# A change to a kernel

A Trainium2 kernel in Tile for eight cores. Each change is traced through the code before it is run; then its result is given, and at the end why.

## The inputs

From the reference program:

~~~python
D_MODEL = 1024
BATCH = 1
SEQ = 2048
DEPTH = 1
N_MIXERS = 3
NORM_EPS = 1e-6
NEG_INF = -1e30
RWKV_HEAD_DIM = 64
RWKV_HEADS = D_MODEL // RWKV_HEAD_DIM
DECAY_LORA = 64
ICLR_LORA = 64
VALUE_LORA = 32
GATE_LORA = 128
RWKV_GN_EPS = 64e-5
N_RWKV_LAYERS = len(range(0, DEPTH, N_MIXERS))
N_VRES = N_RWKV_LAYERS - 1
NSA_HEADS = 16
NSA_KV_GROUPS = 2
NSA_HEAD_DIM = D_MODEL // NSA_HEADS
CMP_BLOCK = 32
CMP_STRIDE = 16
CMP_HIDDEN = 256
SLC_BLOCK = 64
SLC_TOPK = 16
WINDOW = 512
Q_BLOCK = 128
FORCE_BONUS = 1e4
NSA_IN_DIM = NSA_HEADS * NSA_HEAD_DIM + 6 * NSA_KV_GROUPS * NSA_HEAD_DIM + 3 * NSA_HEADS
N_NSA_LAYERS = len(range(1, DEPTH, N_MIXERS))
GLA_HEADS = 4
GLA_KEY_DIM = D_MODEL // 2
GLA_VAL_DIM = D_MODEL
GLA_GATE_LORA = 16
GLA_TAU = 16.0
GLA_CHUNK = 64
GLA_NORM_EPS = 1e-5
GLA_IN_DIM = 2 * GLA_KEY_DIM + 2 * GLA_VAL_DIM + GLA_GATE_LORA
N_GLA_LAYERS = len(range(2, DEPTH, N_MIXERS))
D_FF = 2816
FFN_CONV = 3
~~~

The reference program's inputs, by name, type and shape, before any split over the cores:

~~~text
x: bfloat16 [1, 2048, 1024]
norm_g: bfloat16 [1, 4, 1024]
ffn_w_in: bfloat16 [1, 1024, 5632]
ffn_conv_w: bfloat16 [1, 3, 2816]
ffn_conv_b: bfloat16 [1, 2816]
ffn_w_out: bfloat16 [1, 2816, 1024]
rwkv_mu: bfloat16 [1, 6, 1024]
rwkv_w_rkv: bfloat16 [1, 3, 1024, 1024]
rwkv_w0: bfloat16 [1, 1024]
rwkv_w1: bfloat16 [1, 1024, 64]
rwkv_w2: bfloat16 [1, 64, 1024]
rwkv_a0: bfloat16 [1, 1024]
rwkv_a1: bfloat16 [1, 1024, 64]
rwkv_a2: bfloat16 [1, 64, 1024]
rwkv_g1: bfloat16 [1, 1024, 128]
rwkv_g2: bfloat16 [1, 128, 1024]
rwkv_k_k: bfloat16 [1, 1024]
rwkv_k_a: bfloat16 [1, 1024]
rwkv_r_k: bfloat16 [1, 16, 64]
rwkv_ln_w: bfloat16 [1, 1024]
rwkv_ln_b: bfloat16 [1, 1024]
rwkv_w_o: bfloat16 [1, 1024, 1024]
rwkv_v0: bfloat16 [0, 1024]
rwkv_v1: bfloat16 [0, 1024, 32]
rwkv_v2: bfloat16 [0, 32, 1024]
nsa_w_in: bfloat16 [0, 1024, 1840]
nsa_cmp_w1: bfloat16 [0, 2, 2048, 256]
nsa_cmp_b1: bfloat16 [0, 2, 256]
nsa_cmp_w2: bfloat16 [0, 2, 256, 64]
nsa_cmp_pe: bfloat16 [0, 2, 32, 64]
nsa_w_o: bfloat16 [0, 1024, 1024]
gla_w_in: bfloat16 [0, 1024, 3088]
gla_a_up: bfloat16 [0, 16, 512]
gla_a_bias: bfloat16 [0, 512]
gla_norm_w: bfloat16 [0, 256]
gla_w_o: bfloat16 [0, 1024, 1024]
~~~

## The kernel

This version passes the check below. Parts that the changes do not touch are left out, as marked.

~~~python
import math
import numpy as np
import ml_dtypes
import concourse.bass as bass
from concourse import mybir
from concourse.kernels.custom_comms.mesh import tile_mesh_allgather_device, tile_mesh_alltoall_device
BF = mybir.dt.bfloat16
F32 = mybir.dt.float32
AF = mybir.ActivationFunctionType
OP = mybir.AluOpType
AX = mybir.AxisListType
GROUPS = [list(range(8))]
D = 1024
NF = 22
EPS = 1e-6
EM = math.exp(-0.5)
def input_shard_spec():
    return {}
def _consts():
    cols = {}
    mats = []
    pos = 0
    def add(name, m):
        nonlocal pos
        m = np.asarray(m, np.float32)
        assert m.shape[0] == 128
        cols[name] = (pos, pos + m.shape[1])
        pos += m.shape[1]
        mats.append(m)
# ... lines 30 to 67 left out
def kernel(tc, ins, outs):
    nc = tc.nc
    A, T = nc.scalar, nc.tensor
# ... lines 71 to 81 left out
    def fsz(ap):
        n = 1
        for d in ap.shape[1:]:
            n *= d
        return n
    def act(o, i, f, bias=0.0, scale=1.0, **kw):
        cost["act"] += 0.1 + fsz(o) / 1200.0 + (0.09 if not isinstance(scale, float) else 0)
        return A.activation(o, i, f, bias=bias, scale=scale, **kw)
    class Eng:
        def __init__(self, e, name, base, per):
            self.e, self.name, self.base, self.per = e, name, base, per
        def __getattr__(self, n):
            f = getattr(self.e, n)
            def g(o, *a, **kw):
                cost[self.name] += self.base + fsz(o) * self.per
                return f(o, *a, **kw)
            return g
    V = Eng(nc.vector, "dve", 0.08, 0.0009)
    P = Eng(nc.gpsimd, "pool", 0.1, 0.0018)
    def mm(o, l, r, start=True, stop=True):
        c = max(0.03, fsz(r) / 2100.0)
        if fsz(l) <= 64 and l.shape[0] <= 64:
            c *= 0.55
        cost["pe"] += c
        return T.matmul(o, l, r, start=start, stop=stop, skip_group_check=True)
    class Sched:
        def __init__(self):
            self.streams, self.done = [], {}
            self.t = 0.0
            self.free = {"act": 0.0, "dve": 0.0, "pool": 0.0}
        def add(self, name, prio, gen, deps=()):
            self.streams.append([prio, name, gen, tuple(deps), 0.0])
        def run(self):
            while self.streams:
                best = None
                for st in self.streams:
                    if any(d not in self.done for d in st[3]):
                        continue
                    rdy = max([st[4]] + [self.done[d] for d in st[3]])
                    late = max(0.0, rdy - self.t)
                    key = (0 if late <= 0.05 else late, st[0])
                    if best is None or key < best[0]:
                        best = (key, st, rdy)
                _, st, rdy = best
                for k in cost:
                    cost[k] = 0.0
                self.t = max(self.t, rdy)
                try:
                    lat = next(st[2]) or 0.0
                    fin = False
                except StopIteration:
                    lat, fin = 0.0, True
                self.t += cost["pe"]
                r = self.t + 0.2
                for k in self.free:
                    if cost[k]:
                        self.free[k] = max(self.free[k], r) + cost[k]
                        r = max(r, self.free[k])
                st[4] = r + 0.15 + lat
                if fin:
                    self.done[st[1]] = st[4]
                    self.streams.remove(st)
    with tc.sbuf_pool(name="keep", bufs=1) as keep:
        cst = keep.tile([128, cnp.shape[1]], BF, name="cst")
        C = {k: cst[:, a:b] for k, (a, b) in ccols.items()}
        i64 = C["xinit"][:, 0:64]
        xt = keep.tile([128, 2, D], BF, name="xt")
        xh = keep.tile([1, D], BF, name="xh", tag="kxh")
        rtab = keep.tile([128, 9], F32, name="rtab")
        prow = keep.tile([96, 128], BF, name="prow")
        crow = keep.tile([88, 128], BF, name="crow")
        par = keep.tile([128, 96], F32, name="par")
        cpar = keep.tile([128, 88], F32, name="cpar")
        kas = keep.tile([128, 2, 8], F32, name="kas")
        ha0 = keep.tile([128, 8], F32, name="ha0")
        wl = keep.tile([128, 8, 256], BF, name="wl", tag="kwl")
        w2 = keep.tile([65, D], BF, name="w2", tag="kw2")
        a2 = keep.tile([128, D], BF, name="a2", tag="ka2")
        g2 = keep.tile([128, D], BF, name="g2")
        rhrk = keep.tile([128, 8, 2], BF, name="rhrk")
        small = keep.tile([128, 64], F32, name="small")
        epsn = keep.tile([128, 4], F32, name="epsn")
        x = ins["x"]
        S = nc.sync
        S.dma_start(out=xt[:], in_=x[0, bass.ds(pid * 256, 256), :].rearrange("(t p) d -> p t d", p=128))
        S.dma_start(out=cst[:], in_=cdram[:, :])
        S.dma_start(out=prow[0:48], in_=ins["rwkv_mu"][0].rearrange("c (k p) -> (c k) p", p=128))
        S.dma_start(out=prow[80:88], in_=ins["norm_g"][0, 0].rearrange("(k p) -> k p", p=128))
        S.dma_start(out=xh[:], in_=x[0, bass.ds((pid * 256 + 2047) % 2048, 1), :])
        S.dma_start(out=rtab[:], in_=tdram[bass.ds(pid, 1), :, :].rearrange("o p f -> (o p) f"))
        for n, nm in ((48, "rwkv_k_k"), (56, "rwkv_k_a"), (64, "rwkv_a0")):
            S.dma_start(out=prow[n:n + 8], in_=ins[nm][0].rearrange("(k p) -> k p", p=128))
        S.dma_start(out=prow[72:80], in_=ins["rwkv_r_k"][0].rearrange("(k h) n -> k (h n)", h=2))
        S.dma_start(out=prow[88:96], in_=ins["norm_g"][0, 2].rearrange("(k p) -> k p", p=128))
        S.dma_start(out=wl[:, :, 0:64], in_=ins["rwkv_w1"][0].rearrange("(k p) n -> p k n", p=128))
        S.dma_start(out=wl[:, :, 64:128], in_=ins["rwkv_a1"][0].rearrange("(k p) n -> p k n", p=128))
        S.dma_start(out=wl[:, :, 128:256], in_=ins["rwkv_g1"][0].rearrange("(k p) n -> p k n", p=128))
        S.dma_start(out=w2[0:64], in_=ins["rwkv_w2"][0])
        S.dma_start(out=w2[64:65], in_=ins["rwkv_w0"][0:1, :])
        S.dma_start(out=a2[64:128], in_=ins["rwkv_a2"][0])
# ... lines 182 to 187 left out
        wrr = wpool.tile([128, 8, D], BF, name="wrr")
        wrk_ = wpool.tile([128, 8, D], BF, name="wrk_")
        wv = keep.tile([128, 8, D], BF, name="wv", tag="wvo")
# ... lines 191 to 195 left out
        S.dma_start(out=g2[:], in_=ins["rwkv_g2"][0])
        S.dma_start(out=crow[0:66], in_=ins["ffn_conv_w"][0].rearrange("s (f p) -> (s f) p", p=128))
        S.dma_start(out=crow[66:88], in_=ins["ffn_conv_b"][0].rearrange("(f p) -> f p", p=128))
        wos = ins["rwkv_w_o"][0].rearrange("(k p) n -> p k n", p=128)
        wis = ins["ffn_w_in"][0].rearrange("(k p) (j n) -> p k j n", p=128, j=2)
        p1ctx = tc.sbuf_pool(name="ph1", bufs=1)
        p1 = p1ctx.__enter__()
        psctx = tc.psum_pool(name="ps", bufs=2)
        ps = psctx.__enter__()
        def bank(tag, dt=F32):
            tag = "X" if tag == "X" else "bk"
            return ps.tile([128, 512 if dt == F32 else 1024], dt, name=tag, tag=tag, bufs=2 if tag == "X" else 6)
        b16 = p1.tile([128, 4, 2048], BF, name="b16", tag="b16")
        b12 = p1.tile([128, 6144], BF, name="b12", tag="b12")
# ... lines 210 to 217 left out
        xmv = p1.tile([128, 8, 256], BF, name="xmv", tag="Qq")
        xmr = p1.tile([128, 8, 256], BF, name="xmr")
        xmk = p1.tile([128, 8, 256], BF, name="xmk")
        V.memset(small[:], 1.0)
        act(small[0:1, 60:61], small[0:1, 61:62], AF.Exp)
        MU, KK, KA, A0, RK, G0, G2 = 0, 48, 56, 64, 72, 80, 88
        def mu(c, k=None):
            return par[:, MU + c * 8:MU + c * 8 + 8] if k is None else par[:, MU + c * 8 + k:MU + c * 8 + k + 1]
# ... lines 226 to 232 left out
        rh = p1.tile([1, 1], BF, name="rh")
        dg = p1.tile([128, 2, 128], BF, name="dg")
        pt = bank("sc", BF)
# ... lines 236 to 238 left out
            V.tensor_scalar(dg[:, t], C["ident"], small[:, 8 + t:9 + t], None, OP.mult)
# ... lines 240 to 273 left out
        def sw(ap, k8=True):
            return ap.rearrange("p k (t s n) -> p k t s n", t=2, s=2)
# ... lines 276 to 286 left out
        sched = Sched()
        hw = p1.tile([65, 256], BF, name="hw")
        haT = p1.tile([128, 256], BF, name="haT")
        sigw = p1.tile([128, 2, D], BF, name="sigw")
        tha = p1.tile([128, 8, 256], BF, name="tha")
        sg = p1.tile([128, 256], BF, name="sg")
        sgt = p1.tile([128, 256], BF, name="sgt")
# ... lines 294 to 309 left out
        def genLora():
            for t in range(2):
                for hf in range(2):
                    zp = bank("L")
                    mm(zp[:], hw[:, t * 128:t * 128 + 128], w2[:, hf * 512:hf * 512 + 512])
                    sl = sigw[:, t, hf * 512:hf * 512 + 512]
                    act(sl, zp[:], AF.Tanh, scale=0.5)
                    V.tensor_scalar(sl, sl, 0.5, 0.5, OP.mult, OP.add)
                    yield
            for p2 in range(4):
                zp = bank("inv")
                for i in range(2):
                    p = 2 * p2 + i
                    mm(zp[:, i * 256:i * 256 + 256], a2[64:128, p * 128:p * 128 + 128], haT[64:128])
                for i in range(2):
                    p = 2 * p2 + i
                    act(tha[:, p], zp[:, i * 256:i * 256 + 256], AF.Tanh, scale=0.5, bias=ha0[:, p:p + 1])
                yield
        pwctx = tc.sbuf_pool(name="pw", bufs=2, side="right")
        pw = pwctx.__enter__()
        KPS, KKB = {}, {}
        rsT = pw.tile([16, 256], BF, name="rsT", bufs=1)
        def newton(y, x, tmp):
            V.tensor_scalar(y.bitcast(mybir.dt.int32), x.bitcast(mybir.dt.int32), -0.5, 1597463007.0, OP.mult, OP.add)
            for _ in range(3):
                V.tensor_tensor(tmp, y, y, OP.mult)
                V.tensor_tensor(tmp, tmp, x, OP.mult)
                V.tensor_scalar(tmp, tmp, -0.5, 1.5, OP.mult, OP.add)
                V.tensor_tensor(y, y, tmp, OP.mult)
        def genK():
            ssb = ps.tile([128, 512], F32, name="X", tag="X", bufs=2)
            ssv = ssb[:, 0:32].rearrange("p (t h) -> p t h", t=2)
            sqs = {}
            def ssmm(p):
                for t in range(2):
                    mm(ssv[:, t, 2 * p:2 * p + 2], sqs[p][:, t * 128:t * 128 + 128], C["hones"])
            for p in range(8):
                kpj = bank("pj")
                for k in range(8):
                    mm(kpj[:, 0:256], wr[1][:, k, p * 128:p * 128 + 128], xmk[:, k], k == 0, k == 7)
                kkb = pw.tile([128, 256], BF, name="kkb", bufs=8)
                KKB[p] = kkb
                act(kkb[:], kpj[:, 0:256], AF.Identity, scale=par[:, KK + p:KK + p + 1])
                kf = pw.tile([128, 256], BF, name="kf", tag="kkn")
                P.tensor_scalar(kf[:], tha[:, p], kas[:, 0, p:p + 1], kas[:, 1, p:p + 1], OP.mult, OP.add)
                kp = pw.tile([128, 4, 64], BF, name="kp", bufs=8)
                KPS[p] = kp
                V.tensor_tensor(kp[:].rearrange("p c n -> p (c n)"), kpj[:, 0:256], kf[:], OP.mult)
                sq = pw.tile([128, 256], BF, name="sq", tag="sq")
                P.tensor_tensor(sq[:], kkb[:], kkb[:], OP.mult)
                sqs[p] = sq
                yield
                if p:
                    ssmm(p - 1)
            yield
            ssmm(7)
            nt = pw.tile([128, 3, 32], F32, name="nt", bufs=1)
            V.tensor_scalar(nt[:, 0], ssb[:, 0:32], 1e-24, None, OP.max)
            newton(nt[:, 1], nt[:, 0], nt[:, 2])
            rst = pw.tile([128, 2, 16], BF, name="rst", bufs=1)
            V.tensor_copy(rst[:].rearrange("p t h -> p (t h)"), nt[:, 1])
            yield
            tp = bank("sc", BF)
            for t in range(2):
                T.transpose(tp[0:16, t * 128:t * 128 + 128], rst[:, t], C["ident"])
            V.tensor_copy(rsT[:], tp[0:16, 0:256])
        vu = p1.tile([128, 2, D], BF, name="vu")
        HV = p1.tile([128, 4, 16, 64], BF, name="HV")
        vmean = p1.tile([128, 2, 16], F32, name="vmean")
# ... lines 379 to 395 left out
        lts = p1.tile([128, 8, 2, 4, 128], BF, name="lts", tag="b16")
        QX = p1.tile([128, 6144], BF, name="QX", tag="b12")
        Qt = QX[:, 0:2048].rearrange("p (q c n) -> p q c n", q=8, c=4)
        Xh = QX[:, 2048:5120].rearrange("p (q c n) -> p q c n", q=8, c=3)
        pay = p1.tile([128, 8, 128], BF, name="pay")
        PC = p1.tile([128, 8, 4], F32, name="PC")
        bon = p1.tile([128, 2, 16], F32, name="bon")
        AR, BKT, RH = {}, {}, {}
        def genA(p):
# ... lines 405 to 411 left out
            PR = pw.tile([128, 4, 65], BF, name="PR")
            PB = pw.tile([128, 4, 65], BF, name="PB")
# ... lines 414 to 416 left out
            rs = pw.tile([128, 4, 64], BF, name="rs")
# ... lines 418 to 420 left out
            kkn = pw.tile([128, 4, 64], BF, name="kkn", tag="kkn")
            V.tensor_tensor(kkn[:].rearrange("p c n -> p (c n)"), bcp[:, 0:256], KKB[p][:], OP.mult)
            na = pw.tile([128, 256], BF, name="na")
# ... lines 424 to 427 left out
            ar = pw.tile([128, 2, 4, 64], BF, name="ar", bufs=6)
            AR[p] = ar
            bk = pw.tile([128, 2, 4, 64], BF, name="bk")
            V.tensor_tensor(ar[:, 0], kkn[:], PR[:, :, 0:64], OP.mult)
            V.tensor_tensor(ar[:, 1], rs[:], PR[:, :, 1:65], OP.mult)
            def v4(ap):
                return ap.rearrange("p (t s) n -> p t s n", t=2)
# ... lines 435 to 438 left out
            rb = pw.tile([128, 256], BF, name="rb", tag="sq")
# ... lines 440 to 442 left out
            for h in range(2):
                L = bank("L")
# ... lines 445 to 458 left out
            bkt = pw.tile([128, 4, 128], BF, name="bkt", bufs=6)
# ... lines 460 to 473 left out
            rh0 = pw.tile([128, 2, 2, 128], BF, name="rh0", bufs=6)
            RH[p] = rh0
            act(rh0[:].rearrange("p t j n -> p (t j n)"), rp[:], AF.Copy)
        def units(g):
            for i in range(2):
                for h in range(2):
                    for t in range(2):
                        for e in range(2):
                            yield 2 * g + i, h, 2 * t + e, slice(e * 64, e * 64 + 64), (i * 2 + h) * 2 + t
        def genB(g):
            def ibank():
                b = bank("inv")
                return b, b[:].rearrange("p (u n) -> p u n", u=8)
            def bc(nm):
                return C[nm].unsqueeze(1).broadcast_to([128, 8, 64])
            Tn = pw.tile([128, 8, 64], BF, name="Tn", bufs=4)
            Tt = pw.tile([128, 8, 64], BF, name="Tt", bufs=4)
# ... lines 491 to 498 left out
            for lv in (2, 4, 8, 16, 32):
# ... lines 500 to 503 left out
                Ym = pw.tile([128, 8, 64], BF, name="Ym", bufs=2)
                V.tensor_tensor(Ym[:], bv, bc(f"m{lv}"), OP.mult)
                yield
                Tt2 = pw.tile([128, 8, 64], BF, name="Tt", bufs=4)
# ... lines 508 to 511 left out
                if lv != 32:
                    Tn2 = pw.tile([128, 8, 64], BF, name="Tn", bufs=4)
# ... lines 514 to 520 left out
            GS, NTS = {}, {}
            for i in range(2):
# ... lines 523 to 531 left out
                Gs = pw.tile([128, 2, 128], BF, name="Gs", bufs=4)
# ... lines 533 to 538 left out
            for i in range(2):
# ... lines 540 to 556 left out
                NT = pw.tile([128, 4, 64], BF, name="NT", bufs=4)
# ... lines 558 to 562 left out
            XV = {}
            for i in range(2):
                p = 2 * g + i
                Gs, bkt = GS[i], BKT[p]
                X = bank("X")
# ... lines 568 to 596 left out
        with tc.manual_schedule(engines={mybir.EngineType.PE, mybir.EngineType.Activation, mybir.EngineType.DVE, mybir.EngineType.Pool}):
# ... lines 598 to 606 left out
            sched.run()
        wo = keep.tile([128, 8, D], BF, name="wo", tag="wvo")
        for q in range(4):
            S.dma_start(out=wo[:, 2 * q:2 * q + 2, :], in_=wos[:, 2 * q:2 * q + 2, :])
        lnw = keep.tile([128, D], BF, name="lnw")
        lnb = keep.tile([128, D], BF, name="lnb", tag="kw2")
        rg1 = keep.tile([128, D], BF, name="rg1", tag="ka2")
        rg3 = keep.tile([128, D], BF, name="rg3", tag="kxh")
        S.dma_start(out=lnw[:], in_=ins["rwkv_ln_w"][0:1, :].broadcast_to([128, D]))
        S.dma_start(out=lnb[:], in_=ins["rwkv_ln_b"][0:1, :].broadcast_to([128, D]))
        S.dma_start(out=rg1[:], in_=ins["norm_g"][0, 1:2, :].broadcast_to([128, D]))
        S.dma_start(out=rg3[:], in_=ins["norm_g"][0, 3:4, :].broadcast_to([128, D]))
        pwctx.__exit__(None, None, None)
        w2pool_ctx.__exit__(None, None, None)
        wictx = tc.sbuf_pool(name="wi", bufs=1, side="right", reuse_waits="tile")
        wip = wictx.__enter__()
        FQ = [(0, 6), (6, 12), (12, 17), (17, 22)]
        wiq = []
        def load_wi(pool, q, gate=None):
            f0, f1 = FQ[q]
            n = (f1 - f0) * 128
            w = pool.tile([128, 8, 2, n], BF, name=f"wi{q}")
            wiq.append(w)
            if gate is not None:
                V.tensor_copy(w[0:1, 0:8:2, :, 0], gate.rearrange("o (a b) -> o a b", b=2))
            for k in range(0, 8, 2):
                for j in range(2):
                    S.dma_start(out=w[:, k:k + 2, j], in_=wis[:, k:k + 2, j, f0 * 128:f1 * 128])
        payin = p1.tile([128, 8, 128], BF, name="payin")
        tile_mesh_alltoall_device(tc, payin[:], pay[:], replica_groups=GROUPS)
        So = p1.tile([128, 8, 64], BF, name="So")
        V.memset(So[:, 0], 0.0)
        V.tensor_copy(So[:, 1], payin[:, 0, 64:128])
        for r in range(1, 7):
            sp = bank("sc")
            for h in range(2):
                hs = slice(h * 64, h * 64 + 64)
                mm(sp[hs, 0:64], payin[hs, r, 0:64], So[hs, r])
            V.tensor_tensor(So[:, r + 1], sp[:, 0:64], payin[:, r, 64:128], OP.add)
        Sin = p1.tile([128, 8, 64], BF, name="Sin")
        tile_mesh_alltoall_device(tc, Sin[:], So[:], replica_groups=GROUPS)
        Qq = p1.tile([128, 8, 4, 64], BF, name="Qq", tag="Qq")
        for p in range(8):
            qp = bank("sc")
            qv = qp[:, 0:192].rearrange("p (c n) -> p c n", c=3)
            for c in range(1, 4):
                for h in range(2):
                    hs = slice(h * 64, h * 64 + 64)
                    mm(qv[hs, c - 1], Xh[hs, p, c - 1, 0:64], Qt[hs, p, c])
            V.tensor_scalar(Qq[:, p, 1:4], qv, PC[:, p, 0:1], None, OP.mult)
            P.tensor_scalar(Qq[:, p, 0], Qt[:, p, 0], PC[:, p, 0:1], None, OP.mult)
        Gz = p1.tile([128, 2, D], BF, name="Gz", tag="xmr")
        Bz = p1.tile([128, 2, D], BF, name="Bz", tag="xmk")
        for t in range(2):
            V.tensor_tensor(Bz[:, t].rearrange("p (h n) -> p h n", h=16), vu[:, t].rearrange("p (h n) -> p h n", h=16),
                            bon[:, t].unsqueeze(2).broadcast_to([128, 16, 64]), OP.mult)
            V.tensor_tensor(Bz[:, t], Bz[:, t], lnb[:], OP.add)
            for hf in range(2):
                sl = slice(hf * 512, hf * 512 + 512)
                gp = bank("pj")
                mm(gp[:], sg[:, t * 128:t * 128 + 128], g2[:, sl])
                V.tensor_tensor(Gz[:, t, sl], gp[:], lnw[:, sl], OP.mult)
                V.tensor_tensor(Bz[:, t, sl], Bz[:, t, sl], gp[:], OP.mult)
        psctx.__exit__(None, None, None)
        yctx = tc.psum_pool(name="py", bufs=1, reuse_waits="tile")
        py = yctx.__enter__()
        psctx = tc.psum_pool(name="ps2", bufs=2, reuse_waits="tile")
        ps = psctx.__enter__()
        Y = {(t, h): py.tile([128, 512], F32, name=f"Y{t}{h}") for t in range(2) for h in range(2)}
        zz = p1.tile([1, 512], BF, name="zz")
        V.memset(zz[:], 0.0)
        for t in (1, 0):
            for h in range(2):
                mm(Y[t, h][:], zz[0:1, 0:128], zz[0:1, :], True, False)
                hs = slice(h * 64, h * 64 + 64)
                for p in range(8):
                    for e in range(2):
                        c = 2 * t + e
                        vo = 64 - e * 64
                        mm(Y[t, h][vo:vo + 64, p * 64:p * 64 + 64], lts[:, p, h, c, 64:128], HV[:, c, 2 * p + h, :], False, True)
                for p in range(8):
                    for e in range(2):
                        c = 2 * t + e
                        vo = 64 - e * 64
                        if c:
                            mm(Y[t, h][vo:vo + 64, p * 64:p * 64 + 64], Qt[hs, p, c], Xh[hs, p, c - 1, 64:128], False, True)
        load_wi(wip, 0, Sin[0:1, 0, 0:8])
        zb = p1.tile([128, 2, D], BF, name="zb", tag="sigw")
        hb = keep.tile([128, 2, D], F32, name="hb")
        hnb = QX[:, 5120:6144]
        hnT = keep.tile([128, 8, 258], BF, name="hnT")
        gv_ = p1.tile([128, 2, 2, 8], F32, name="gv_")
        rstd = p1.tile([128, 2, 2, 8], F32, name="rstd")
        ntmp = p1.tile([128, 16], F32, name="ntmp")
        sqb = p1.tile([128, 512], BF, name="sqb")
        zT = p1.tile([128, 8, 256], BF, name="zT", tag="tha")
        halo_out = keep.tile([128, 8, 16], BF, name="halo_out")
        halo_in = keep.tile([128, 16], BF, name="halo_in")
        for t in (1, 0):
            for h in range(2):
# ... lines 707 to 712 left out
                act(sqb[:], Y[t, h][:], AF.Square)
                V.tensor_reduce(gv_[:, t, h], sqb[:].rearrange("p (q n) -> p q n", q=8), AX.X, OP.add)
            V.tensor_scalar(gv_[:, t], gv_[:, t], 1.0 / 64, 64e-5, OP.mult, OP.add)
            newton(rstd[:, t].rearrange("p h q -> p (h q)"), gv_[:, t].rearrange("p h q -> p (h q)"), ntmp[:])
            for h in range(2):
                def pv(ap):
                    return ap.rearrange("p (q h n) -> p q h n", q=8, h=2)[:, :, h]
                zv = pv(zb[:, t])
                V.tensor_tensor(zv, Y[t, h][:].rearrange("p (q n) -> p q n", q=8),
                                rstd[:, t, h].unsqueeze(2).broadcast_to([128, 8, 64]), OP.mult)
                V.tensor_tensor(zv, zv, pv(Gz[:, t]), OP.mult)
                V.tensor_tensor(zv, zv, pv(Bz[:, t]), OP.add)
            for q in range(2):
                zp = ps.tile([128, 512], F32, name="tr")
# ... lines 727 to 730 left out
                if q:
                    V.tensor_copy(zo, zp[:].rearrange("p (a n) -> p a n", a=4))
                else:
                    act(zo, zp[:].rearrange("p (a n) -> p a n", a=4), AF.Copy)
            ops = []
            for hf in range(2):
                op = ps.tile([128, 512], F32, name="wo")
                ops.append(op)
                for k in range(8):
                    mm(op[:], zT[:, k, t * 128:t * 128 + 128], wo[:, k, hf * 512:hf * 512 + 512], k == 0, k == 7)
                act(sqb[:], op[:], AF.Square, accum_out=small[:, 16 + hf:17 + hf])
            so = 16 + 8 * t
            V.tensor_tensor(small[:, so + 2:so + 3], small[:, 16:17], small[:, 17:18], OP.add)
            P.tensor_scalar(small[:, so + 3:so + 4], small[:, so + 2:so + 3], 1.0 / D, EPS, OP.mult, OP.add)
            P.tensor_tensor(small[:, so + 4:so + 5], small[:, so + 3:so + 4], epsn[:, 3:4], OP.pow)
            for hf in range(2):
                sl = slice(hf * 512, hf * 512 + 512)
                V.scalar_tensor_tensor(hb[:, t, sl], ops[hf][:], small[:, so + 4:so + 5], rg1[:, sl], OP.mult, OP.mult)
                V.tensor_tensor(hb[:, t, sl], hb[:, t, sl], xt[:, t, sl], OP.add)
            act(hnb, hb[:, t], AF.Square, accum_out=small[:, so + 5:so + 6])
            P.tensor_scalar(small[:, so + 6:so + 7], small[:, so + 5:so + 6], 1.0 / D, EPS, OP.mult, OP.add)
            P.tensor_tensor(small[:, so + 7:so + 8], small[:, so + 6:so + 7], epsn[:, 3:4], OP.pow)
            V.tensor_scalar(hnb, hb[:, t], small[:, so + 7:so + 8], None, OP.mult)
            for q in range(2):
                tp = ps.tile([128, 1024], BF, name="tr")
                for k4 in range(4):
                    k = 4 * q + k4
                    T.transpose(tp[:, k4 * 128:k4 * 128 + 128], hnb[:, k * 128:k * 128 + 128], C["ident"])
                for k4 in range(4):
                    k = 4 * q + k4
                    o = hnT[:, k, 2 + t * 128:130 + t * 128]
                    i = tp[:, k4 * 128:k4 * 128 + 128]
                    if k4 % 2:
                        act(o, i, AF.Identity, scale=par[:, G2 + k:G2 + k + 1])
                    else:
                        V.tensor_scalar(o, i, par[:, G2 + k:G2 + k + 1], None, OP.mult)
# ... lines 767 to 769 left out
        hsel = keep.tile([128, 16, 8], F32, name="hsel")
        V.tensor_tensor(hsel[:].rearrange("p f r -> p r f"), halo_out[:], rtab[:, 0:8].unsqueeze(2).broadcast_to([128, 8, 16]), OP.mult)
        hred = keep.tile([128, 16], F32, name="hred")
        V.tensor_reduce(hred[:], hsel[:], AX.X, OP.add)
        V.tensor_copy(hnT[:, :, 0:2], hred[:].rearrange("p (k n) -> p k n", k=8))
        load_wi(wip, 1, halo_out[0:1, 0, 0:8])
        load_wi(wip, 2, halo_out[0:1, 0, 0:8])
# ... lines 777 to 779 left out
        with tc.sbuf_pool(name="ffn", bufs=1, reuse_waits="tile") as fp, \
                tc.sbuf_pool(name="ffw", bufs=3, reuse_waits="tile") as fw, \
                tc.psum_pool(name="ps3", bufs=2, reuse_waits="tile") as ps:
            wout = fp.tile([128, NF, D], BF, name="wout")
            load_wi(fp, 3)
# ... lines 785 to 787 left out
            ctp = ps.tile([128, 1024], BF, name="up", tag="up")
            T.transpose(ctp[:, 0:88], crow[:], C["ident"][0:88, 0:88])
            V.tensor_copy(cpar[:], ctp[:, 0:88])
            actT = fp.tile([128, NF, 256], BF, name="actT")
            for f in range(NF):
# ... lines 793 to 795 left out
                up = ps.tile([128, 512], F32, name="up")
                for k in range(8):
                    mm(up[:, 0:256], wt[:, k, 1, fo:fo + 128], hnT[:, k, 2:258], k == 0, k == 7)
                gt = ps.tile([128, 512], F32, name="gt")
                for k in range(8):
                    mm(gt[:, 0:258], wt[:, k, 0, fo:fo + 128], hnT[:, k, :], k == 0, k == 7)
                c1 = fw.tile([128, 256], F32, name="c1")
# ... lines 803 to 805 left out
                sl = fw.tile([128, 256], BF, name="sl")
# ... lines 807 to 809 left out
            evctx = tc.sbuf_pool(name="evp", bufs=1, side="right", reuse_waits="tile")
            evp = evctx.__enter__()
            ev = evp.tile([128, 2, 8, D], BF, name="ev")
            ob = evp.tile([128, 2, D], BF, name="ob")
            junk2 = evp.tile([128, 512], BF, name="junk2")
            orow = out.rearrange("o (r t p) d -> o p r t d", r=8, p=128)[0]
            for t in range(2):
                ops = []
                b0 = 40 + 8 * t
                for hf in range(2):
                    op = ps.tile([128, 512], F32, name="fo", bufs=4)
# ... lines 821 to 827 left out
                for hf in range(2):
                    sl = slice(hf * 512, hf * 512 + 512)
                    fo_ = evp.tile([128, 512], F32, name="fot", bufs=2)
# ... lines 831 to 837 left out
~~~

## The check

Each version is built for the chip and then run in the instruction-level simulator with its race detector on. The run must end, and the outputs must be finite and agree with the reference within bounds. A version can fail by a data race, a semaphore race, a deadlock, NaN or inf, wrong values, a read of memory that it has not written, or a refusal by the build. The simulator fills memory that was never written with NaN and refuses most reads of bytes that still belong to an earlier tile. Tile gives a tile its slot at its first write; tiles of one tag take their slots in the order in which the code first writes them, while other ready work may be reordered; a deadlock over slots is found when the kernel is built.

## Change 1, to the kernel above

~~~diff
--- before.py
+++ after.py
@@ -105,7 +105,8 @@
         cost["pe"] += c
         return T.matmul(o, l, r, start=start, stop=stop, skip_group_check=True)
     class Sched:
-        def __init__(self):
+        def __init__(self, filler=None):
+            self.filler = filler
             self.streams, self.done = [], {}
             self.t = 0.0
             self.free = {"act": 0.0, "dve": 0.0, "pool": 0.0}
@@ -123,6 +124,8 @@
                     if best is None or key < best[0]:
                         best = (key, st, rdy)
                 _, st, rdy = best
+                if self.filler is not None and rdy - self.t > 0.3:
+                    self.filler(int((rdy - self.t) / 0.26))
                 for k in cost:
                     cost[k] = 0.0
                 self.t = max(self.t, rdy)
@@ -202,9 +205,16 @@
         p1 = p1ctx.__enter__()
         psctx = tc.psum_pool(name="ps", bufs=2)
         ps = psctx.__enter__()
+        warm = keep.tile([128, 512], BF, name="warm")
+        V.memset(warm[:], 0.0)
+        def filler(n):
+            if n > 0:
+                w = ps.tile([128, 512], F32, name="dm", tag="dm", bufs=1)
+                for _ in range(n):
+                    mm(w[:], warm[:, 0:128], warm[:])
         def bank(tag, dt=F32):
             tag = "X" if tag == "X" else "bk"
-            return ps.tile([128, 512 if dt == F32 else 1024], dt, name=tag, tag=tag, bufs=2 if tag == "X" else 6)
+            return ps.tile([128, 512 if dt == F32 else 1024], dt, name=tag, tag=tag, bufs=2 if tag == "X" else 5)
         b16 = p1.tile([128, 4, 2048], BF, name="b16", tag="b16")
         b12 = p1.tile([128, 6144], BF, name="b12", tag="b12")
         tmpv = b16[:, 0].rearrange("p (k n) -> p k n", k=8)
@@ -284,7 +294,7 @@
             qs = slice(4 * q, 4 * q + 4)
             V.tensor_tensor(xmr[:, qs], xmr[:, qs], yT[:, qs, 2:258], OP.add)
         xm = {"r": xmr, "k": xmk, "v": xmv}
-        sched = Sched()
+        sched = Sched(filler)
         hw = p1.tile([65, 256], BF, name="hw")
         haT = p1.tile([128, 256], BF, name="haT")
         sigw = p1.tile([128, 2, D], BF, name="sigw")
@@ -594,6 +604,29 @@
                 p = 2 * g + i
                 V.tensor_scalar(pay[:, p, 0:64], XV[i][:, 3, 0:64], PC[:, p, 0:1], None, OP.mult)
                 act(pay[:, p, 64:128], XV[i][:, 3, 64:128], AF.Copy)
+        LD = {}
+        def genLd():
+            wo = keep.tile([128, 8, D], BF, name="wo", tag="wvo")
+            for q in range(4):
+                S.dma_start(out=wo[:, 2 * q:2 * q + 2, :], in_=wos[:, 2 * q:2 * q + 2, :])
+            lnw = keep.tile([128, D], BF, name="lnw")
+            lnb = keep.tile([128, D], BF, name="lnb", tag="kw2")
+            rg1 = keep.tile([128, D], BF, name="rg1", tag="ka2")
+            rg3 = keep.tile([128, D], BF, name="rg3", tag="kxh")
+            S.dma_start(out=lnw[:], in_=ins["rwkv_ln_w"][0:1, :].broadcast_to([128, D]))
+            S.dma_start(out=lnb[:], in_=ins["rwkv_ln_b"][0:1, :].broadcast_to([128, D]))
+            S.dma_start(out=rg1[:], in_=ins["norm_g"][0, 1:2, :].broadcast_to([128, D]))
+            S.dma_start(out=rg3[:], in_=ins["norm_g"][0, 3:4, :].broadcast_to([128, D]))
+            LD.update(wo=wo, lnw=lnw, lnb=lnb, rg1=rg1, rg3=rg3)
+            yield
+        def genBz():
+            Bz = p1.tile([128, 2, D], BF, name="Bz", tag="xmk")
+            LD["Bz"] = Bz
+            for t in range(2):
+                P.tensor_tensor(Bz[:, t].rearrange("p (h n) -> p h n", h=16), vu[:, t].rearrange("p (h n) -> p h n", h=16),
+                                bon[:, t].unsqueeze(2).broadcast_to([128, 16, 64]), OP.mult)
+                P.tensor_tensor(Bz[:, t], Bz[:, t], LD["lnb"][:], OP.add)
+            yield
         with tc.manual_schedule(engines={mybir.EngineType.PE, mybir.EngineType.Activation, mybir.EngineType.DVE, mybir.EngineType.Pool}):
             sched.add("lora", 0, genLora())
             sched.add("K", 1, genK(), ["lora"])
@@ -604,105 +637,118 @@
             for g in range(4):
                 deps = [f"A{2 * g}", f"A{2 * g + 1}"] + ([f"B{g - 2}"] if g > 1 else [])
                 sched.add(f"B{g}", 12 + 6 * g, genB(g), deps)
+            sched.add("ld", 3, genLd(), ["lora", "V"])
+            sched.add("bz", 40, genBz(), ["ld", "A7"])
             sched.run()
-        wo = keep.tile([128, 8, D], BF, name="wo", tag="wvo")
-        for q in range(4):
-            S.dma_start(out=wo[:, 2 * q:2 * q + 2, :], in_=wos[:, 2 * q:2 * q + 2, :])
-        lnw = keep.tile([128, D], BF, name="lnw")
-        lnb = keep.tile([128, D], BF, name="lnb", tag="kw2")
-        rg1 = keep.tile([128, D], BF, name="rg1", tag="ka2")
-        rg3 = keep.tile([128, D], BF, name="rg3", tag="kxh")
-        S.dma_start(out=lnw[:], in_=ins["rwkv_ln_w"][0:1, :].broadcast_to([128, D]))
-        S.dma_start(out=lnb[:], in_=ins["rwkv_ln_b"][0:1, :].broadcast_to([128, D]))
-        S.dma_start(out=rg1[:], in_=ins["norm_g"][0, 1:2, :].broadcast_to([128, D]))
-        S.dma_start(out=rg3[:], in_=ins["norm_g"][0, 3:4, :].broadcast_to([128, D]))
+        wo, lnw, rg1, rg3, Bz = (LD[k] for k in ("wo", "lnw", "rg1", "rg3", "Bz"))
         pwctx.__exit__(None, None, None)
         w2pool_ctx.__exit__(None, None, None)
+        ptctx = tc.sbuf_pool(name="pt", bufs=1, side="right", reuse_waits="tile")
+        pt_ = ptctx.__enter__()
         wictx = tc.sbuf_pool(name="wi", bufs=1, side="right", reuse_waits="tile")
         wip = wictx.__enter__()
         FQ = [(0, 6), (6, 12), (12, 17), (17, 22)]
         wiq = []
-        def load_wi(pool, q, gate=None):
+        def load_wi(pool, q):
             f0, f1 = FQ[q]
             n = (f1 - f0) * 128
             w = pool.tile([128, 8, 2, n], BF, name=f"wi{q}")
             wiq.append(w)
-            if gate is not None:
-                V.tensor_copy(w[0:1, 0:8:2, :, 0], gate.rearrange("o (a b) -> o a b", b=2))
             for k in range(0, 8, 2):
                 for j in range(2):
                     S.dma_start(out=w[:, k:k + 2, j], in_=wis[:, k:k + 2, j, f0 * 128:f1 * 128])
-        payin = p1.tile([128, 8, 128], BF, name="payin")
-        tile_mesh_alltoall_device(tc, payin[:], pay[:], replica_groups=GROUPS)
-        So = p1.tile([128, 8, 64], BF, name="So")
-        V.memset(So[:, 0], 0.0)
-        V.tensor_copy(So[:, 1], payin[:, 0, 64:128])
-        for r in range(1, 7):
-            sp = bank("sc")
-            for h in range(2):
-                hs = slice(h * 64, h * 64 + 64)
-                mm(sp[hs, 0:64], payin[hs, r, 0:64], So[hs, r])
-            V.tensor_tensor(So[:, r + 1], sp[:, 0:64], payin[:, r, 64:128], OP.add)
-        Sin = p1.tile([128, 8, 64], BF, name="Sin")
-        tile_mesh_alltoall_device(tc, Sin[:], So[:], replica_groups=GROUPS)
-        Qq = p1.tile([128, 8, 4, 64], BF, name="Qq", tag="Qq")
-        for p in range(8):
-            qp = bank("sc")
-            qv = qp[:, 0:192].rearrange("p (c n) -> p c n", c=3)
-            for c in range(1, 4):
-                for h in range(2):
-                    hs = slice(h * 64, h * 64 + 64)
-                    mm(qv[hs, c - 1], Xh[hs, p, c - 1, 0:64], Qt[hs, p, c])
-            V.tensor_scalar(Qq[:, p, 1:4], qv, PC[:, p, 0:1], None, OP.mult)
-            P.tensor_scalar(Qq[:, p, 0], Qt[:, p, 0], PC[:, p, 0:1], None, OP.mult)
-        Gz = p1.tile([128, 2, D], BF, name="Gz", tag="xmr")
-        Bz = p1.tile([128, 2, D], BF, name="Bz", tag="xmk")
-        for t in range(2):
-            V.tensor_tensor(Bz[:, t].rearrange("p (h n) -> p h n", h=16), vu[:, t].rearrange("p (h n) -> p h n", h=16),
-                            bon[:, t].unsqueeze(2).broadcast_to([128, 16, 64]), OP.mult)
-            V.tensor_tensor(Bz[:, t], Bz[:, t], lnb[:], OP.add)
-            for hf in range(2):
-                sl = slice(hf * 512, hf * 512 + 512)
-                gp = bank("pj")
-                mm(gp[:], sg[:, t * 128:t * 128 + 128], g2[:, sl])
-                V.tensor_tensor(Gz[:, t, sl], gp[:], lnw[:, sl], OP.mult)
-                V.tensor_tensor(Bz[:, t, sl], Bz[:, t, sl], gp[:], OP.mult)
         psctx.__exit__(None, None, None)
         yctx = tc.psum_pool(name="py", bufs=1, reuse_waits="tile")
         py = yctx.__enter__()
         psctx = tc.psum_pool(name="ps2", bufs=2, reuse_waits="tile")
         ps = psctx.__enter__()
-        Y = {(t, h): py.tile([128, 512], F32, name=f"Y{t}{h}") for t in range(2) for h in range(2)}
+        def tr():
+            return ps.tile([128, 512], F32, name="tr", tag="tr", bufs=2)
+        def filler2(n):
+            if n > 0:
+                w = tr()
+                for _ in range(n):
+                    mm(w[:], warm[:, 0:128], warm[:])
+        payin = p1.tile([128, 8, 128], BF, name="payin")
+        So = p1.tile([128, 8, 64], BF, name="So")
+        Sin = p1.tile([128, 8, 64], BF, name="Sin")
+        Qq = p1.tile([128, 8, 4, 64], BF, name="Qq", tag="Qq")
+        Gz = p1.tile([128, 2, D], BF, name="Gz", tag="xmr")
         zz = p1.tile([1, 512], BF, name="zz")
-        V.memset(zz[:], 0.0)
-        for t in (1, 0):
-            for h in range(2):
-                mm(Y[t, h][:], zz[0:1, 0:128], zz[0:1, :], True, False)
-                hs = slice(h * 64, h * 64 + 64)
-                for p in range(8):
-                    for e in range(2):
-                        c = 2 * t + e
-                        vo = 64 - e * 64
-                        mm(Y[t, h][vo:vo + 64, p * 64:p * 64 + 64], lts[:, p, h, c, 64:128], HV[:, c, 2 * p + h, :], False, True)
-                for p in range(8):
-                    for e in range(2):
-                        c = 2 * t + e
-                        vo = 64 - e * 64
-                        if c:
-                            mm(Y[t, h][vo:vo + 64, p * 64:p * 64 + 64], Qt[hs, p, c], Xh[hs, p, c - 1, 64:128], False, True)
-        load_wi(wip, 0, Sin[0:1, 0, 0:8])
         zb = p1.tile([128, 2, D], BF, name="zb", tag="sigw")
-        hb = keep.tile([128, 2, D], F32, name="hb")
-        hnb = QX[:, 5120:6144]
+        hb = keep.tile([128, 2, D], BF, name="hb")
         hnT = keep.tile([128, 8, 258], BF, name="hnT")
         gv_ = p1.tile([128, 2, 2, 8], F32, name="gv_")
         rstd = p1.tile([128, 2, 2, 8], F32, name="rstd")
-        ntmp = p1.tile([128, 16], F32, name="ntmp")
-        sqb = p1.tile([128, 512], BF, name="sqb")
+        ntmp = p1.tile([128, 2, 16], F32, name="ntmp")
         zT = p1.tile([128, 8, 256], BF, name="zT", tag="tha")
         halo_out = keep.tile([128, 8, 16], BF, name="halo_out")
         halo_in = keep.tile([128, 16], BF, name="halo_in")
-        for t in (1, 0):
+        hsel = keep.tile([128, 16, 8], F32, name="hsel")
+        hred = keep.tile([128, 16], F32, name="hred")
+        gsc = keep.tile([1, 4], BF, name="gsc")
+        Y = {(t, h): py.tile([128, 512], F32, name=f"Y{t}{h}") for t in range(2) for h in range(2)}
+        V.memset(zz[:], 0.0)
+        V.memset(So[:, 0], 0.0)
+        tile_mesh_alltoall_device(tc, payin[:], pay[:], replica_groups=GROUPS)
+        post = Sched(filler2)
+        def genChain():
+            yield 3.2
+            V.tensor_copy(So[:, 1], payin[:, 0, 64:128])
+            yield
+            for r in range(1, 7):
+                sp = tr()
+                for h in range(2):
+                    hs = slice(h * 64, h * 64 + 64)
+                    mm(sp[hs, 0:64], payin[hs, r, 0:64], So[hs, r])
+                V.tensor_tensor(So[:, r + 1], sp[:, 0:64], payin[:, r, 64:128], OP.add)
+                yield
+            tile_mesh_alltoall_device(tc, Sin[:], So[:], replica_groups=GROUPS)
+            yield 2.3
+            S.dma_start(out=gsc[0:1, 0:1], in_=Sin[0:1, 0, 0:1])
+            load_wi(wip, 0)
+        def genQ():
+            for p in range(8):
+                qp = tr()
+                qv = qp[:, 0:192].rearrange("p (c n) -> p c n", c=3)
+                for c in range(1, 4):
+                    for h in range(2):
+                        hs = slice(h * 64, h * 64 + 64)
+                        mm(qv[hs, c - 1], Xh[hs, p, c - 1, 0:64], Qt[hs, p, c])
+                if p % 2:
+                    V.tensor_scalar(Qq[:, p, 1:4], qv, PC[:, p, 0:1], None, OP.mult)
+                else:
+                    act(Qq[:, p, 1:4], qv, AF.Identity, scale=PC[:, p, 0:1])
+                P.tensor_scalar(Qq[:, p, 0], Qt[:, p, 0], PC[:, p, 0:1], None, OP.mult)
+                yield
+        def genG():
+            for t in range(2):
+                for hf in range(2):
+                    sl = slice(hf * 512, hf * 512 + 512)
+                    gp = tr()
+                    mm(gp[:], sg[:, t * 128:t * 128 + 128], g2[:, sl])
+                    gs = pt_.tile([128, 512], BF, name="gs", tag="gsb", bufs=2)
+                    act(gs[:], gp[:], AF.Copy)
+                    V.tensor_tensor(Gz[:, t, sl], gs[:], lnw[:, sl], OP.mult)
+                    V.tensor_tensor(Bz[:, t, sl], Bz[:, t, sl], gs[:], OP.mult)
+                    yield
+        def genY0(t, h):
+            hs = slice(h * 64, h * 64 + 64)
+            mm(Y[t, h][:], zz[0:1, 0:128], zz[0:1, :], True, False)
+            for p in range(8):
+                for e in range(2):
+                    c = 2 * t + e
+                    vo = 64 - e * 64
+                    mm(Y[t, h][vo:vo + 64, p * 64:p * 64 + 64], lts[:, p, h, c, 64:128], HV[:, c, 2 * p + h, :], False, True)
+            yield
+            for p in range(8):
+                for e in range(2):
+                    c = 2 * t + e
+                    vo = 64 - e * 64
+                    if c:
+                        mm(Y[t, h][vo:vo + 64, p * 64:p * 64 + 64], Qt[hs, p, c], Xh[hs, p, c - 1, 64:128], False, True)
+        def genT(t):
+            so = 16 + 8 * t
             for h in range(2):
                 hs = slice(h * 64, h * 64 + 64)
                 for p in range(8):
@@ -710,70 +756,84 @@
                         c = 2 * t + e
                         vo = 64 - e * 64
                         mm(Y[t, h][vo:vo + 64, p * 64:p * 64 + 64], Qq[hs, p, c], Sin[hs, p], False, True)
-                act(sqb[:], Y[t, h][:], AF.Square)
-                V.tensor_reduce(gv_[:, t, h], sqb[:].rearrange("p (q n) -> p q n", q=8), AX.X, OP.add)
-            V.tensor_scalar(gv_[:, t], gv_[:, t], 1.0 / 64, 64e-5, OP.mult, OP.add)
-            newton(rstd[:, t].rearrange("p h q -> p (h q)"), gv_[:, t].rearrange("p h q -> p (h q)"), ntmp[:])
+                sq = pt_.tile([128, 512], BF, name="sqt", tag="sqt", bufs=4)
+                act(sq[:], Y[t, h][:], AF.Square)
+                V.tensor_reduce(gv_[:, t, h], sq[:].rearrange("p (q n) -> p q n", q=8), AX.X, OP.add)
+                yield
+            x = gv_[:, t].rearrange("p h q -> p (h q)")
+            y = rstd[:, t].rearrange("p h q -> p (h q)")
+            nt = ntmp[:, t]
+            V.tensor_scalar(x, x, 16.0 / 64, 16 * 64e-5, OP.mult, OP.add)
+            V.tensor_scalar(y.bitcast(mybir.dt.int32), x.bitcast(mybir.dt.int32), -0.5, 1597463007.0, OP.mult, OP.add)
+            for it in range(2):
+                V.tensor_tensor(nt, y, y, OP.mult)
+                V.scalar_tensor_tensor(nt, nt, 1.0 if it == 0 else 0.25, x, OP.mult, OP.mult)
+                V.scalar_tensor_tensor(y, nt, -3.0, y, OP.add, OP.mult)
+            yield 0.8
+            def pv(ap, h):
+                return ap.rearrange("p (q h n) -> p q h n", q=8, h=2)[:, :, h]
             for h in range(2):
-                def pv(ap):
-                    return ap.rearrange("p (q h n) -> p q h n", q=8, h=2)[:, :, h]
-                zv = pv(zb[:, t])
-                V.tensor_tensor(zv, Y[t, h][:].rearrange("p (q n) -> p q n", q=8),
+                V.tensor_tensor(pv(zb[:, t], h), Y[t, h][:].rearrange("p (q n) -> p q n", q=8),
                                 rstd[:, t, h].unsqueeze(2).broadcast_to([128, 8, 64]), OP.mult)
-                V.tensor_tensor(zv, zv, pv(Gz[:, t]), OP.mult)
-                V.tensor_tensor(zv, zv, pv(Bz[:, t]), OP.add)
+            V.tensor_tensor(zb[:, t], zb[:, t], Gz[:, t], OP.mult)
+            V.tensor_tensor(zb[:, t], zb[:, t], Bz[:, t], OP.add)
+            yield
             for q in range(2):
-                zp = ps.tile([128, 512], F32, name="tr")
+                zp = tr()
                 for p4 in range(4):
                     p = 4 * q + p4
                     mm(zp[:, p4 * 128:p4 * 128 + 128], zb[:, t, p * 128:p * 128 + 128], C["perm"])
                 zo = zT[:, 4 * q:4 * q + 4, t * 128:t * 128 + 128]
-                if q:
-                    V.tensor_copy(zo, zp[:].rearrange("p (a n) -> p a n", a=4))
-                else:
-                    act(zo, zp[:].rearrange("p (a n) -> p a n", a=4), AF.Copy)
-            ops = []
-            for hf in range(2):
-                op = ps.tile([128, 512], F32, name="wo")
-                ops.append(op)
-                for k in range(8):
-                    mm(op[:], zT[:, k, t * 128:t * 128 + 128], wo[:, k, hf * 512:hf * 512 + 512], k == 0, k == 7)
-                act(sqb[:], op[:], AF.Square, accum_out=small[:, 16 + hf:17 + hf])
-            so = 16 + 8 * t
-            V.tensor_tensor(small[:, so + 2:so + 3], small[:, 16:17], small[:, 17:18], OP.add)
-            P.tensor_scalar(small[:, so + 3:so + 4], small[:, so + 2:so + 3], 1.0 / D, EPS, OP.mult, OP.add)
+                act(zo, zp[:].rearrange("p (a n) -> p a n", a=4), AF.Copy)
+            yield
+            op = ps.tile([128, 1024], F32, name="wo", tag="wo", bufs=1)
+            for k in range(8):
+                for hf in range(2):
+                    mm(op[:, hf * 512:hf * 512 + 512], zT[:, k, t * 128:t * 128 + 128], wo[:, k, hf * 512:hf * 512 + 512], k == 0, k == 7)
+            jk = pt_.tile([128, 1024], BF, name="jk", tag="jk", bufs=1)
+            act(jk[:], op[:], AF.Square, accum_out=small[:, so:so + 1])
+            P.tensor_scalar(small[:, so + 3:so + 4], small[:, so:so + 1], 1.0 / D, EPS, OP.mult, OP.add)
             P.tensor_tensor(small[:, so + 4:so + 5], small[:, so + 3:so + 4], epsn[:, 3:4], OP.pow)
-            for hf in range(2):
-                sl = slice(hf * 512, hf * 512 + 512)
-                V.scalar_tensor_tensor(hb[:, t, sl], ops[hf][:], small[:, so + 4:so + 5], rg1[:, sl], OP.mult, OP.mult)
-                V.tensor_tensor(hb[:, t, sl], hb[:, t, sl], xt[:, t, sl], OP.add)
-            act(hnb, hb[:, t], AF.Square, accum_out=small[:, so + 5:so + 6])
+            yield 1.0
+            V.scalar_tensor_tensor(hb[:, t], op[:], small[:, so + 4:so + 5], rg1[:], OP.mult, OP.mult)
+            V.tensor_tensor(hb[:, t], hb[:, t], xt[:, t], OP.add)
+            act(jk[:], hb[:, t], AF.Square, accum_out=small[:, so + 5:so + 6])
             P.tensor_scalar(small[:, so + 6:so + 7], small[:, so + 5:so + 6], 1.0 / D, EPS, OP.mult, OP.add)
             P.tensor_tensor(small[:, so + 7:so + 8], small[:, so + 6:so + 7], epsn[:, 3:4], OP.pow)
-            V.tensor_scalar(hnb, hb[:, t], small[:, so + 7:so + 8], None, OP.mult)
+            yield 1.0
+            V.tensor_scalar(dg[:, t], C["ident"], small[:, so + 7:so + 8], None, OP.mult)
+            yield
             for q in range(2):
-                tp = ps.tile([128, 1024], BF, name="tr")
+                tp = tr()
                 for k4 in range(4):
                     k = 4 * q + k4
-                    T.transpose(tp[:, k4 * 128:k4 * 128 + 128], hnb[:, k * 128:k * 128 + 128], C["ident"])
-                for k4 in range(4):
-                    k = 4 * q + k4
-                    o = hnT[:, k, 2 + t * 128:130 + t * 128]
-                    i = tp[:, k4 * 128:k4 * 128 + 128]
-                    if k4 % 2:
-                        act(o, i, AF.Identity, scale=par[:, G2 + k:G2 + k + 1])
-                    else:
-                        V.tensor_scalar(o, i, par[:, G2 + k:G2 + k + 1], None, OP.mult)
+                    mm(tp[:, k4 * 128:k4 * 128 + 128], hb[:, t, k * 128:k * 128 + 128], dg[:, t])
+                if q == 0:
+                    V.tensor_tensor(hnT[:, 0:4, 2 + t * 128:130 + t * 128], tp[:].rearrange("p (k n) -> p k n", k=4),
+                                    par[:, G2:G2 + 4].unsqueeze(2).broadcast_to([128, 4, 128]), OP.mult)
+                else:
+                    for k4 in range(4):
+                        k = 4 * q + k4
+                        act(hnT[:, k, 2 + t * 128:130 + t * 128], tp[:, k4 * 128:k4 * 128 + 128], AF.Identity, scale=par[:, G2 + k:G2 + k + 1])
             if t == 1:
                 V.tensor_copy(halo_in[:].rearrange("p (k n) -> p k n", k=8), hnT[:, :, 256:258])
                 tile_mesh_allgather_device(tc, halo_out[:], halo_in[:], "R P F -> S P R F", replica_groups=GROUPS)
-        hsel = keep.tile([128, 16, 8], F32, name="hsel")
-        V.tensor_tensor(hsel[:].rearrange("p f r -> p r f"), halo_out[:], rtab[:, 0:8].unsqueeze(2).broadcast_to([128, 8, 16]), OP.mult)
-        hred = keep.tile([128, 16], F32, name="hred")
-        V.tensor_reduce(hred[:], hsel[:], AX.X, OP.add)
-        V.tensor_copy(hnT[:, :, 0:2], hred[:].rearrange("p (k n) -> p k n", k=8))
-        load_wi(wip, 1, halo_out[0:1, 0, 0:8])
-        load_wi(wip, 2, halo_out[0:1, 0, 0:8])
+                S.dma_start(out=gsc[0:1, 1:2], in_=halo_out[0:1, 0, 0:1])
+                load_wi(wip, 1)
+                load_wi(wip, 2)
+            yield
+        with tc.manual_schedule(engines={mybir.EngineType.PE, mybir.EngineType.Activation, mybir.EngineType.DVE, mybir.EngineType.SP}):
+            post.add("chain", 0, genChain())
+            for i, (t, h) in enumerate(((1, 0), (1, 1), (0, 0), (0, 1))):
+                post.add(f"y{t}{h}", 5, genY0(t, h))
+            post.add("q", 4, genQ())
+            post.add("g", 3, genG())
+            for i, t in enumerate((1, 0)):
+                post.add(f"T{t}", 10 + i, genT(t), ["chain", "q", "g", f"y{t}0", f"y{t}1"])
+            post.run()
+            V.tensor_tensor(hsel[:].rearrange("p f r -> p r f"), halo_out[:], rtab[:, 0:8].unsqueeze(2).broadcast_to([128, 8, 16]), OP.mult)
+            V.tensor_reduce(hred[:], hsel[:], AX.X, OP.add)
+            V.tensor_copy(hnT[:, :, 0:2], hred[:].rearrange("p (k n) -> p k n", k=8))
         psctx.__exit__(None, None, None)
         yctx.__exit__(None, None, None)
         p1ctx.__exit__(None, None, None)
@@ -807,6 +867,7 @@
                 act(sl[:], c1[:], AF.Silu)
                 V.tensor_tensor(actT[:, f], up[:, 0:256], sl[:], OP.mult)
             wictx.__exit__(None, None, None)
+            ptctx.__exit__(None, None, None)
             evctx = tc.sbuf_pool(name="evp", bufs=1, side="right", reuse_waits="tile")
             evp = evctx.__enter__()
             ev = evp.tile([128, 2, 8, D], BF, name="ev")
~~~

### Trace

1. The diff, in order.
- `Sched` takes a `filler` and calls it when the chosen stream is more than 0.3 late.
- A `warm` tile (keep, 1 KiB per partition) and `filler` with PSUM tag "dm", bufs=1. Tag "bk" goes from 6 to 5.
- `genLd` and `genBz` move wo, lnw, lnb, rg1, rg3 and Bz into the first scheduled region. The tags are wvo, kw2, ka2, kxh and xmk.
- Pool `pt` on the right: gsb 2, sqt 4, jk 1. The gate copy in `load_wi` is removed, and `gsc` DMAs take its place.
- PSUM pools py (4 banks) and ps2 (tag "tr" 2; tag "wo" [128,1024] F32, bufs=1).
- The tail becomes streams chain, q, g, y.., T1, T0 under a second `manual_schedule` with PE, Activation, DVE and SP. hb becomes BF, the newton is rewritten, and hnT comes from a matmul with dg.
- `ptctx.__exit__` after wi.

2. PSUM banks. First region: X 2 + bk 5 + dm 1 = 8. Second: Y 4 + tr 2 + wo 2 (1024 F32 = 4 KiB = two banks) = 8. Both fit. The two halves of `op` lie in separate banks, so each half's `k == 0` start clears only its own bank, which is what the Trainium skill's zero-region rule gives.

3. Does bk at 5 starve the first region? The printed generators (genLora, genK) evacuate each bank before their yield. genA, genB and genV are partly left out, so this is not settled. The filler's "dm" tile has no reader and its own tag, so it holds no bk slot.

4. Moved loads. wo takes wv's slot and `ld` depends on "V". lnb and rg1 take w2's and a2's slots, whose printed readers are in genLora, and `ld` depends on "lora". Bz takes xmk's slot; its printed reader is genK. The stream named "V" and the deps of the A streams are in left-out lines. `LD["lnb"]` exists before `genBz` runs because bz depends on "ld". Pool reads only SBUF there (vu, bon, lnb).

5. Newton. x = 16(v+eps), seed y ≈ x^-1/2. Trip 0: nt = y²·x ≈ 1, y = (nt−3)y ≈ −2x^-1/2. Trip 1: nt = 4/x·0.25·x ≈ 1, y ≈ −2·(−2x^-1/2) = 4x^-1/2 = (v+eps)^-1/2. The scale is right and two trips from a 3.4% seed leave about 5e-6.

6. Small columns: so = 24 for t=1, 16 for t=0. Columns so, so+3 to so+7 are 24, 27–31 and 16, 19–23, which are disjoint. `hb` as lhsT with `dg` = ident·rstd gives the scaled transpose, and both are bf16. gsc is written by two DMAs and never read. The removed gate had made each wi load wait for Sin or halo_out; now SP is in the manual order and the gsc DMA ahead of the loads carries that wait.

7. Tags "tr", "gsb", "sqt". Each tr tile is written and read inside one segment; gs likewise; sq has 4 slots for 4 tiles. No holder crosses a yield with its slot needed elsewhere.

8. Tags "wo" and "jk", bufs=1. Each `genT(t)` makes its own `op` and `jk`. T1 writes `act(jk[:], op[:], AF.Square, ...)`, then `yield 1.0`, and only in the next segment has `V.scalar_tensor_tensor(hb[:, t], op[:], ...)` and `act(jk[:], hb[:, t], AF.Square, ...)`. Both slots are therefore held across a yield. Question: can T0's op segment be emitted in that gap? `Sched.run` decides, so it has to be run by hand.

9. T1 and T0 have equal deps, so every other stream is done and only these two remain. Take 0 as their ready time, with engines free.
- s1/s2: 16 matmuls × 0.0168 = 0.268 pe, act 0.527, reduce 0.087. T1s1: t=0.268, T1 ready 1.232. T0s1: t=0.536, ready 1.759. T1s2: t=1.5, ready 2.464. T0s2: t=2.027, ready 2.991.
- s3: 8 DVE ops × 0.0944 = 0.755, lat 0.8. T1: dve to 3.596, ready 4.546. T0: dve to 4.351, ready 5.301.
- s4: 2×0.541 + 2×1.002 = 3.085. T1 at 4.546: dve to 7.831, ready 7.981. T0 at 5.301: dve to 10.916, ready 11.066.
- T1s5 at 7.981: 8×0.061 = 0.488 pe, two acts 1.053. t=8.469, ready 9.872.
- T1 (9.872) precedes T0 (11.066). T1s6: 16×0.244 = 3.9 pe, t=13.772. r=13.972, act 0.953 to 14.925, pool 0.204 to 15.129, ready 15.129+0.15+1.0 = 16.279.

10. At t=13.772 T0 (11.066) has late 0, so T0s5 goes: t=14.26, act from 14.925 to 15.978, ready 16.128. Now the keys are T1: 16.279−14.26 = 2.02, prio 10; T0: 1.87, prio 11. The key compares lateness first, so T0s6 is picked before T1s7. With t6 the clock after T1s6, T1 is ready at t6+2.507 and T0 at t6+2.357; this gap of 0.15 does not depend on the start, as long as T0s5 is ready by t6, and it is by 2.7.

11. Emitted order on Activation: act(jk1, op1); T0's two zo copies; act(jk0, op0); later act(jk1, hb1). The engine list includes `mybir.EngineType.Activation`, so this is its order. jk0 is a second tile of a tag with one slot; its first write needs jk1 released, and release depends on all accessors of jk1, the last being act(jk1, hb1). That instruction stands behind act(jk0, op0) in the same in-order queue. The cycle is closed.

12. Does "wo" make its own cycle? op0's matmuls wait for the DVE read of op1 in T1s7. That read waits on Pool's so+4, which needs only act(jk1, op1), already ahead. So op alone is only a stall; jk is the cycle.

13. Remaining: pt is 2048+4096+2048 = 8 KiB against about 5 KiB saved (hb 4 KiB, sqb 1 KiB) and 1 KiB for warm. The total cannot be formed, as lines of `_consts`, which set the width of `cst`, are left out, and the growth is small. Exit order on the right is wi then pt, last in first out.

14. Weighing: values, banks and moved readers hold as far as printed. The single-slot "jk" with T0's op segment emitted inside T1's gap is fixed by the emission model and does not depend on timing at run time. The slot deadlock should be found at build, before any value exists. What could spare it is only an unseen cost detail that reverses a 0.15 margin.

Verdict before the run: it deadlocks (chance of passing: 8 in 100).

### Result

The version deadlocked.

~~~text
concourse.bass_interp.DeadlockException: Deadlock detected!
Tile jk_3747 (needed by I-3748, InstActivation from kernel.py::89) is waiting for a slot of tag 'jk' (without tag= or offset=, a tile's tag is its name) of pool 'pt' (bufs=1); all of that tag's slots are held by jk_3706.
If the tiles on a line above must be live at the same time, raise bufs= for their tag or give some of them another tag.
Core 0, ins I-3749, InstTensorScalarPtr from kernel.py::97 deadlocked waiting for instruction I-3748, InstActivation from kernel.py::89 to complete in instruction I-3749
Core 0, ins I-3750, InstTensorTensor from kernel.py::97 deadlocked waiting for instruction I-3749, InstTensorScalarPtr from kernel.py::97 to complete in instruction I-3750
Core 0, ins I-3753, InstActivation from kernel.py::89 deadlocked waiting for instruction I-3748, InstActivation from kernel.py::89 to start in instruction I-3753
Core 0, ins I-3754, InstTensorScalarPtr from kernel.py::97 deadlocked waiting for instruction I-3753, InstActivation from kernel.py::89 to complete in instruction I-3754
Core 0, ins I-3755, InstTensorTensor from kernel.py::97 deadlocked waiting for instruction I-3754, InstTensorScalarPtr from kernel.py::97 to complete in instruction I-3755
Core 0, ins I-3768, InstActivation from kernel.py::89 deadlocked waiting for instruction I-3748, InstActivation from kernel.py::89 to complete in instruction I-3768
Core 0, ins I-3768, InstActivation from concourse/kernels/
~~~

## Trying a fix

Steps 8 to 11 found it: `jk_3706` is T1's tile and `jk_3747` T0's, needed by I-3748, `act(jk[:], op[:], ...)`. I-3753, T1's `act(jk[:], hb[:, t], ...)`, waits for I-3748 to start. The square of `hb` needs a tile of its own, so that none is held over `yield 1.0`.

~~~diff
--- before.py
+++ after.py
@@ -798,4 +798,5 @@
             V.scalar_tensor_tensor(hb[:, t], op[:], small[:, so + 4:so + 5], rg1[:], OP.mult, OP.mult)
             V.tensor_tensor(hb[:, t], hb[:, t], xt[:, t], OP.add)
+            jk = pt_.tile([128, 1024], BF, name="jk", tag="jk", bufs=1)
             act(jk[:], hb[:, t], AF.Square, accum_out=small[:, so + 5:so + 6])
             P.tensor_scalar(small[:, so + 6:so + 7], small[:, so + 5:so + 6], 1.0 / D, EPS, OP.mult, OP.add)
~~~

Each of the four `jk` tiles now has one accessor, an Activation write. In the order T1, T0, T1, T0 each waits only for an earlier instruction of that queue, with one slot and no added space. The single `wo` slot remains a stall: T1's DVE read of `op` needs nothing from T0. The risk is a hidden fault further on, in the collectives with their new order or in the values after `hb` became BF. Chance of passing: 73 in 100.

The patched version passed the check.

The pass confirms that a fresh `jk` for the `hb` square ends the slot cycle, and the check finds no fault behind it in the collectives or the values; the patched version was not run on a chip. The patch cures the fault and gives up no part of the change. The one `wo` slot is still held over `yield 1.0`, so T0's `op` matmuls wait for T1's DVE read.

## Why change 1 failed

A tile's slot is released only after its last access. With one slot and a fixed engine order, no other tile of that tag may have its first write on that engine between two accesses of the holder on the same engine. This comes from the code and the slot rule, and the message confirms it. In the kernel before the change `sqb` was one tile made before the loop over t, so no second tile of its tag waited for a slot.

On a chip. The build stops while the instructions are being ordered, so no program exists and nothing reaches a chip.

The trace in hindsight. The forecast was right, by the real cause. Steps 8 to 11 decided it, and they hold but for one sentence of step 9. Recounted, the margin stands: T1 is ready at t6+2.507 and T0 at t6+2.357, which follow from act 0.953, 1.053 and pool 0.204.

That sentence of step 9 is false: T1 and T0 do not have equal deps, for T1 names y10 and y11 and T0 names y00 and y01. This is harmless, since the y streams cost only PE time and end before the chain, which both wait for.

Three other sentences are too wide, none bearing on the fault. In step 3, genK holds `ssb`, a bank of tag "X", across its yields, so the sentence is true of the "bk" banks only. In step 6, `load_wi(fp, 3)` never had a gate. In step 7, the "tr" tile of `filler2` is written and never read.

Step 12 held too: the message names tag 'jk' and not "wo", and the patched version passed with "wo" still at one slot. The deadlock settles the doubt of step 14 about the 0.15 margin. Steps 3 and 4 rested partly on left-out lines, and step 13's space total was not formed. The patched version adds no space and leaves those lines alone, and its pass shows that the three hold for the check.

To carry over. When a straight loop becomes generator streams under a fixed engine order, check each tile of a `bufs=1` tag that is accessed on both sides of a yield. If another stream's first write of that tag can be emitted in the gap, and the holder's later access stands behind it on the same engine or depends on an instruction that does, the slot's release stands behind its waiter. A tag with more slots has the same fault once all of them are held in this way.
